# A change to a kernel

A Trainium2 kernel in raw Bass. Each change is traced through the code before it is run; then its result is given, and at the end why.

## The inputs

From the reference program:

~~~python
D_MODEL = 1024
BATCH = 1
SEQ = 256
DEPTH = 1
N_HEADS_A = 8
N_KV_HEADS_A = 2
HEAD_DIM_A = 64
IDX_HEADS = 8
IDX_DIM = 64
TOPK_MAX = 256
Q_BLOCK = 128
CONV_CH = 512
CONV_WIDTH = 31
N_MEM = 256
MEM_HEADS = 4
MEM_HEAD_DIM = 128
N_BRANCHES = 3
N_GROUPS = 4
EXPERTS_PER_GROUP = 8
N_EXPERTS = N_GROUPS * EXPERTS_PER_GROUP
TOP_K_INNER = 2
D_FF_EXPERT = 256
ROPE_THETA = 10000.0
EPS = 1e-6
SPLIT_SIZES = (
    N_HEADS_A * HEAD_DIM_A,
    N_KV_HEADS_A * HEAD_DIM_A,
    N_KV_HEADS_A * HEAD_DIM_A,
    IDX_HEADS * IDX_DIM,
    IDX_DIM,
    IDX_HEADS,
    2 * CONV_CH,
    MEM_HEADS * MEM_HEAD_DIM,
    N_BRANCHES * D_MODEL,
)
IN_COLS = sum(SPLIT_SIZES)
DEPTH_2 = 2
HEAD_DIM = 64
MIX_WIDTH = D_MODEL
ATT_Q_HEADS = (MIX_WIDTH // 2) // HEAD_DIM
ATT_KV_HEADS = 2
ATT_GROUP = ATT_Q_HEADS // ATT_KV_HEADS
ATT_WIDTH = ATT_Q_HEADS * HEAD_DIM
ATT_KV_WIDTH = ATT_KV_HEADS * HEAD_DIM
WINDOW = 128
BLOCK = 128
RWKV_HEADS = (MIX_WIDTH // 4) // HEAD_DIM
N_MOD = 9
def setup_inputs(seed=0):
    out = dict(first_inputs(seed))
    for name, value in second_inputs(seed + 1).items():
        if name != "x":
            out[name + "_2"] = value
    return out
def setup_inputs(seed=0):
    import zlib
    import numpy as np
    out = dict(_drawn_inputs(seed))
    spreads = {}
    factors = {'b_gate': 8.0,
     'ln_b': 4.933,
     'g_mem': 3.443,
     'g_qm': 8.0,
     'g_km': 3.572,
     'b_re': 8.0,
     'att_q_gain_2': 7.604,
     'att_k_gain_2': 7.569,
     'att_sinks_2': 12.271,
     'rwkv_w_w2_2': 8.0,
     'rwkv_a0_2': 3.63,
     'rwkv_a_w2_2': 4.054,
     'rwkv_k_k_2': 2.67,
     'rwkv_gn_w_2': 3.482,
     'rwkv_gn_b_2': 21.868}
    for name, (base, spread) in spreads.items():
        noise = np.random.default_rng([zlib.crc32(name.encode()), seed]).standard_normal(out[name].shape)
        drawn = base * np.exp(spread * noise) if base else spread * noise
        out[name] = __import__('jax').numpy.asarray(drawn.astype(out[name].dtype))
    for name, factor in factors.items():
        out[name] = (out[name] * factor).astype(out[name].dtype)
    return out
~~~

## The kernel

This version passes the check below. Parts that the changes do not touch are left out, as marked.

~~~python
import math
from contextlib import ExitStack
import numpy as np
import concourse.bass as bass
from concourse import mybir
P = 128
D = 1024
KD = D // P
T = 256
NT = T // P
EPS = 1e-6
NEG = -1e30
PAD = -3e38
TAKEN1 = 3e38
TAKEN2 = 2e38
TOPK = 64
HEADS = 8
N_EXP = 32
N_GROUP = 4
PER_GROUP = N_EXP // N_GROUP
TAPS = 31
LAYERS = 2
D_FF = 2816
CHUNK = 64
SLOTS = 6
SLAB = 2048
RING = 7
ADA_COLS = 576
ADA_SLABS = 9 * D // ADA_COLS
DECAY_C = math.exp(-0.5)
KK_SHIFT = 24
def _constants():
# ... lines 33 to 35 left out
    half = (p[:, None] // 64 == p[None, :] // 64).astype(np.float32)
# ... lines 37 to 59 left out
    reset = np.tile((np.arange(T) % CHUNK != 0).astype(np.float32), (P, 1))
# ... lines 61 to 67 left out
    at, where = 0, {}
    for name, v in parts.items():
        where[name] = (at, v.shape[1])
        at += v.shape[1]
    return np.ascontiguousarray(np.concatenate(list(parts.values()), axis=1)), where
ROWS_1 = [("g_mix", 8), ("g_mem", 8), ("g_ffn", 8), ("b_gate", 24), ("conv_b", 4), ("ln_g", 4),
          ("ln_b", 4), ("g_qa", 1), ("g_ka", 1), ("g_idx_k", 1), ("g_qm", 1), ("g_km", 1), ("c_2", 8)]
ROWS_2 = [("g_ffn1_2", 8), ("g_mix_2", 8), ("g_ffn2_2", 8), ("att_q_gain_2", 1), ("att_k_gain_2", 1),
          ("rwkv_mu_2", 8), ("rwkv_w0_2", 2), ("rwkv_a0_2", 2), ("rwkv_k_k_2", 2), ("rwkv_k_a_2", 2),
          ("rwkv_r_k_2", 2), ("rwkv_gn_w_2", 2), ("rwkv_gn_b_2", 2), ("conv_w_2", 6)]
SEMAPHORES = {
    "const_in": "constants", "x_in": "tokens", "mem_in": "memory tokens", "rows_in": "the small inputs",
    **{f"slab{s}_in": "a weight slab in this slot" for s in range(SLOTS)},
    "ada_in": "a slab of w_ada", "out_written": "the result is in DRAM",
    "for_act": "a product for ScalarE", "for_dve": "a product for VectorE",
    "read_by_act": "ScalarE has read one and written what came of it",
    "read_by_dve": "VectorE has read one and written what came of it",
    "up_done": "gate|up of 128 hidden features", "down_done": "a unit's part of the output",
    "comb_done": "an expert's combine weights on every partition", "ada_sum": "adaLN sums over partitions",
    "y_done": "the recurrence's output is complete",
    "act_step": "a step of its own chain", "params": "parameter columns", "c_act": "silu(c)",
    "sq": "four chunks of squares", "rs": "reciprocal norms", "ki_sq": "squares of the index key",
    "qka_sq": "squares of attention queries and key", "qkm_sq": "squares of memory queries and keys",
    "rl_ready": "rectified index logits", "glu_in": "conv value and gate", "att_exp": "exponentials and sums",
    "att_pT": "transposed probabilities", "oa_ready": "sparse attention output", "om_ready": "memory attention output",
    "swa_ready": "window attention output", "ob_ready": "conv branch output", "router_exp": "the router's exponentials",
# ... lines 94 to 119 left out
class Seen:
    def __init__(self):
        self.n, self.i, self.per, self.at = {}, None, {}, {}
    def __call__(self, name, k=1):
        self.n[name] = self.n.get(name, 0) + k
        if self.i is not None:
            return self.i * self.per[name] + self.n[name]
        return self.n[name]
    def enter(self, i, per):
        self.i, self.per, self.at = i, per, dict(self.n)
    def leave(self, turns):
        for name, v in self.n.items():
            grew = v - self.at.get(name, 0)
            if grew:
                assert grew == self.per[name], (name, grew, self.per[name])
                self.n[name] = self.at.get(name, 0) + grew * turns
        self.i = None
def build(nc, a, out, dbg=None):
    F = mybir.dt.float32
    ALU = mybir.AluOpType
    ACT = mybir.ActivationFunctionType
    AX = mybir.AxisListType.X
    _, CW = _constants()
    n_const = sum(w for _, w in CW.values())
    ctx = ExitStack()
    with ctx:
        def sb(name, shape):
            return ctx.enter_context(nc.sbuf_tensor(name, shape, F))
        S = {name: ctx.enter_context(nc.semaphore(name)) for name in SEMAPHORES}
        const = sb("const", [P, n_const])
        slab = [sb(f"slab{i}", [P, SLAB]) for i in range(SLOTS)]
# ... lines 151 to 153 left out
        b_ada = sb("b_ada", [P, LAYERS * 72])
        ada = sb("ada", [P, LAYERS * 72])
        brow = sb("brow", [1, 52])
        bbc = sb("bbc", [P, 52])
        router = sb("router", [P, KD, 36])
        lora_wa = sb("lora_wa", [P, LAYERS, T])
        lora_g = sb("lora_g", [P, LAYERS, T])
        c_act = sb("c_act", [P, KD])
        modg = sb("modg", [P, LAYERS * 6, KD])
        xT = sb("xT", [P, KD, T])
        hT = sb("hT", [P, KD, T])
        sq = sb("sq", [P, KD, T])
        rows = sq[:, :, :].rearrange("p a b -> p (a b)")[:, 0:5 * P].rearrange("p (a b) -> p a b", a=5)
        lnt = sb("lnt", [P, 512])
        rsB = sb("rsB", [P, 512])
        silu = sb("silu", [P, 2, T])
        gu = sb("gu", [P, 2, T])
        sel = sb("sel", [P, 2, T])
        combT = sb("combT", [P, T])
        tiny = sb("tiny", [P, 160])
        region_n = 25700
        region_at = (nc.sbuf_base + 31) // 32 * 32
        region = sb("region", [P, region_n])
        bank = [ctx.enter_context(nc.psum_tensor(f"bank{i}", [P, 512], F)) for i in range(8)]
        def C(name, lo=0, hi=None):
            at, w = CW[name]
            return const[:, at + lo:at + (w if hi is None else hi)]
        def layout(start, **sizes):
            views, at = {}, start
            for name, shape in sizes.items():
                n = int(np.prod(shape))
                v = region[:, at:at + n]
                if len(shape) == 2:
                    v = v.rearrange("p (a b) -> p a b", a=shape[0])
                elif len(shape) == 3:
                    v = v.rearrange("p (a b c) -> p a b c", a=shape[0], b=shape[1])
                views[name] = v
                at += n
            assert at <= region_n, at
            return views
        B1 = layout(0, qi=(4, T), ki=(T,), wi=(NT, 8), ka=(T,), kdup=(2, T), va=(NT, P), qa=(4, T),
                    u=(4, 30 + T), ug=(4, T), y=(4, T), qm=(4, T), km=(4, T), vm=(NT, 512),
                    memh=(8, T), gate=(24, T), oa=(4, T), score=(NT, T), pick=(NT, T), amask=(NT, T),
                    sc=(2, 512), pr=(2, 512), pT=(2, 512), tmp=(512,), tmp2=(512,))
        B1["om"], B1["ob"], B1["merged"] = B1["qi"], B1["ug"], B1["memh"]
        B1["rl"] = B1["sc"].rearrange("p a (b c) -> p a b c", b=2)
        xin = B1["gate"][:, 0:8, :].rearrange("p a b -> p (a b)").rearrange("p (t d) -> p t d", t=NT)
        memin = B1["gate"][:, 8:16, :].rearrange("p a b -> p (a b)").rearrange("p (t d) -> p t d", t=NT)
        memT = B1["gate"][:, 16:24, :]
        M = layout(0, ada_in=(KD, ADA_COLS), ada_acc=(2, ADA_COLS))
        FR = mybir.dt.float32r
        split_at = [region_at + 4 * (KD + 2) * ADA_COLS]
        def split(name, shape):
            t = nc.alloc_sbuf_tensor_at(name, [P, *shape], FR, offset=split_at[0])
            split_at[0] += 4 * int(np.prod(shape))
            assert split_at[0] <= region_at + 4 * region_n
            return t
        w_hi = [split(f"w_hi{x}", [SLAB]) for x in range(3)]
        w_lo = [split(f"w_lo{x}", [SLAB]) for x in range(3)]
        h_hi, h_lo = split("h_hi", [KD, T]), split("h_lo", [KD, T])
# ... lines 214 to 227 left out
        def par_at(name, layer=None):
            spec, tile = (ROWS_1, par1) if layer is None else (ROWS_2, par2)
            at = 0 if layer is None else layer * sum(n for _, n in ROWS_2)
            for nm, n in spec:
                if nm == name:
                    return tile, at, n
                at += n
            raise KeyError(name)
        def col(name, j=0, layer=None):
            tile, at, _ = par_at(name, layer)
            return tile[:, at + j:at + j + 1]
        ROUTE = {}
# ... lines 240 to 244 left out
        def route(name, t, n):
            at = ROUTE[name][0]
            return rscratch[:, t, at:at + n]
        def row_loads():
            at = 0
            for name, n in ROWS_1:
                yield from one_row(0, at, n, a[name][0])
                at += n
            at = 0
            for l in range(LAYERS):
                for name, n in ROWS_2:
                    src = a[name][l]
                    if len(src.shape) == 2:
                        src = src.rearrange("a b -> (a b)")
                    yield from one_row(1, at, n, src)
                    at += n
            yield rows[0:TAPS * 4, 2, :], a["conv_w"][0, :, 0, :].rearrange("k (c p) -> (k c) p", p=P)
            for l in range(LAYERS):
                yield rows[0:72, 3 + l, :], a["b_ada_2"][l].rearrange("(c p) -> c p", p=P)
                yield lora_wa[0:64, l, :], a["rwkv_w_w2_2"][l]
                yield lora_wa[64:128, l, :], a["rwkv_a_w2_2"][l]
                yield lora_g[:, l, :], a["rwkv_g_w2_2"][l]
            yield brow[0:1, 0:4], a["b_rg"]
            yield brow[0:1, 4:36], a["b_re"]
            yield brow[0:1, 36:52], a["att_sinks_2"].rearrange("(o l) h -> o (l h)", o=1)
            yield router[:, :, 0:4], a["w_rg"][0].rearrange("(k p) c -> p k c", p=P)
            yield router[:, :, 4:36], a["w_re"][0].rearrange("(k p) c -> p k c", p=P)
        def one_row(tile, at, n, src):
            if src.shape[0] == 64:
                for half in range(2):
                    yield rows[at:at + 1, tile, half * 64:half * 64 + 64], src.rearrange("(o p) -> o p", o=1)
            else:
                yield rows[at:at + n, tile, :], src.rearrange("(c p) -> c p", p=P)
        def b3(ap, n):
            return ap.unsqueeze(1).to_broadcast([ap.shape[0], n, ap.shape[1]])
# ... lines 280 to 284 left out
        GROUPS = [(t, h) for t in range(NT) for h in (0, 1, 4, 5)]
        MEM_GROUPS = [(t, h) for t in range(NT) for h in (0, 2)]
        @block.tensor
        def _(pe):
            w = Seen()
            n_slab = [0]
            made = {"lo0_ready": 0, "lo1_ready": 0, "lo2_ready": 0}
            def mm(o, lhsT, rhs, start=False):
                return nc.tensor.matmul(o, lhsT, rhs, start=start, stop=True, skip_group_check=True)
            def product(consumer):
                n = len(ring)
                if n >= RING:
                    who, k = ring[n - RING]
                    pe.wait_ge(S["read_by_" + who], k)
                b = n % RING
                ring.append((consumer, sum(r == consumer for r, _ in ring) + 1))
                (for_act if consumer == "act" else for_dve).append(b)
                return bank[b]
            def quiet():
                for who in ("act", "dve"):
                    k = sum(r == who for r, _ in ring)
                    if k:
                        pe.wait_ge(S["read_by_" + who], k)
            def arrive(k=16):
                s = n_slab[0] % SLOTS
                n_slab[0] += 1
                pe.wait_ge(S[f"slab{s}_in"], w(f"slab{s}_in", k))
                return slab[s]
            def used(name):
                count = {"for_act": len(for_act), "for_dve": len(for_dve), **made}
                slab_end.append((name, count[name]))
            def transpose(o, in_, last=None):
                k = in_.shape[0]
                return nc.tensor.transpose(o, in_, C("eye")[0:k, 0:k])
            def project(rhs, nblocks, consumer, kc=KD, k=16, first=None, per_slab=None):
                per = per_slab or SLAB // (kc * P)
                for b in range(nblocks):
# ... lines 322 to 324 left out
                    for j in range(kc):
                        if first and b == 0:
                            pe.wait_ge(S[first], w(first))
                        m = mm(ps[:, 0:T], s[:, j, (b % per) * P:(b % per + 1) * P], rhs[:, j, :], j == 0)
                    m.then_inc(S["for_" + consumer], 1)
                    if b % per == per - 1 or b == nblocks - 1:
                        used("for_" + consumer)
            def norm_sum(kc=KD):
                ps = product("act")
                for j in range(kc):
                    if j % 4 == 0:
                        pe.wait_ge(S["sq"], w("sq"))
                    m = mm(ps[:, 0:T], C("ones"), sq[:, j, :], j == 0)
                m.then_inc(S["for_act"], 1)
            def pair_sum(src, mat="half", consumer="act"):
                ps = product(consumer)
                n = src.shape[-1] if len(src.shape) == 2 else 2 * T
                mm(ps[:, 0:n], C(mat), src, True).then_inc(S["for_" + consumer], 1)
            def attend(groups, q, kdup, v, pr, pT, mem=False):
                width = [P * (t + 1) for t in range(NT)] if not mem else [T, T]
                for g in range(len(groups) + 1):
# ... lines 346 to 378 left out
            def mm3(o, hi, lo, x_hi, x_lo):
                mm(o, hi, x_hi)
                mm(o, hi, x_lo)
                return mm(o, lo, x_hi)
            def glu_unit(u, moe):
                if moe:
                    pe.wait_ge(S["sel"], w("sel"))
                    mm(bank[2][:, 0:T], C("ones")[0:N_EXP, :], sel[0:N_EXP, u, :], True).then_inc(S["comb_done"], 1)
                for j in range(2):
                    n_slab[0] += 1
# ... lines 389 to 409 left out
                used("lo2_ready")
            def glu(turns, tail, moe):
                quiet()
                glu_starts.append((n_slab[0], {f"slab{s}_in": w.n.get(f"slab{s}_in", 0) for s in range(SLOTS)}))
                for b in range(4, 8):
                    mm(bank[b][:, :], zero[:, 0:P], zero[:, :], True)
                for i in range(KD):
                    pe.wait_ge(S["h_split"], w("h_split"))
                if not moe:
                    w("hn", KD)
                at = n_slab[0]
                with pe.Fori(0, turns) as i:
                    n0, made0 = len(slab_end), dict(made)
                    w.enter(i, {"gu_ready": 4, "sel": 2, "ada_done": 1, "lo0_ready": 2, "lo1_ready": 2, "lo2_ready": 2})
                    for u in range(2):
                        glu_unit(u, moe)
                    if moe:
                        pe.wait_ge(S["ada_done"], w("ada_done"))
                        for b in range(9):
                            m = mm(bank[3][:, b:b + 1], ada_acc[:, b * P:(b + 1) * P], C("ones")[:, 0:1], b == 0)
                        m.then_inc(S["ada_sum"], 1)
                    w.leave(turns)
                n_slab[0] += 6 * (turns - 1)
                body = slab_end[n0:]
                for r in range(1, turns):
                    slab_end.extend((name, k + 2 * r) for name, k in body)
                for name in made:
                    made[name] = made0[name] + 2 * turns
                for u in range(tail):
                    glu_unit(u, moe)
                for n in range(at, n_slab[0]):
                    w(f"slab{n % SLOTS}_in", 16 if (n - at) % 3 == 2 else 32)
# ... lines 442 to 456 left out
            ps = product("act")
            mm(ps[:, 0:52], C("ones")[0:1, :], brow[0:1, :], True).then_inc(S["for_act"], 1)
            norm_sum()
            project(hT, 4, "act", first="hn")
# ... lines 461 to 566 left out
            for l in range(LAYERS):
                for part in range(2):
# ... lines 569 to 573 left out
                    V = B2
# ... lines 575 to 618 left out
                    for lev in range(6):
                        for g in range(2):
                            pe.wait_ge(S["off_ready"], w("off_ready"))
                            ps = product("act")
                            for x in range(4):
                                X = slice(x * P, (x + 1) * P)
                                m = mm(ps[:, X], V["off"][:, g, X], V["Tm"][:, g, X], x == 0)
                            m.then_inc(S["for_act"], 1)
                        for g in range(2):
                            pe.wait_ge(S["m1_ready"], w("m1_ready"))
                            if lev < 5:
                                ps = product("dve")
                                for x in range(4):
                                    X = slice(x * P, (x + 1) * P)
# ... lines 633 to 635 left out
                            for x in range(4):
                                X = slice(x * P, (x + 1) * P)
                                m = mm(ps[:, X], V["M1"][:, g, X], V["TT"][:, g, X], x == 0)
                            m.then_inc(S["for_dve"], 1)
                    for c4 in range(T // CHUNK):
# ... lines 641 to 645 left out
                        for h in range(4):
                            X = slice((2 * t + h // 2) * P, (2 * t + h // 2 + 1) * P)
# ... lines 648 to 659 left out
                        for h in range(4):
                            X = slice((2 * t + h // 2) * P, (2 * t + h // 2 + 1) * P)
# ... lines 662 to 673 left out
                        if c4 % 2:
                            for h in range(4):
                                X = slice((2 * t + h // 2) * P, (2 * t + h // 2 + 1) * P)
# ... lines 677 to 717 left out
        def _(act):
# ... lines 719 to 723 left out
            def tables(name):
                if table[0] != name:
                    nc.scalar.preload_act_table_set(name)
                    table[0] = name
            LNEXP, SIG, SILU = "natural_log_exp_and_others", "sigmoid_and_others", "silu_and_others"
            def take():
                act.wait_ge(S["for_act"], w("for_act"))
                return bank[next(banks)]
            def read(ins):
                ins.then_inc(S["read_by_act"], 1)
                w("read_by_act")
            def link(ins):
                ins.then_inc(S["act_step"], 1)
                act.wait_ge(S["act_step"], w("act_step"))
            def evac(dst, src_cols=None, func=ACT.Copy, shape=None, **kw):
                ps = take()
                src = ps[:, 0:src_cols or T]
                if shape:
                    src = src.rearrange("p (a b) -> p a b", a=shape)
                read(nc.scalar.activation(dst, src, func, **kw))
            def rsqrt_of(ps_ap, dst, scale, bias, sem=None):
                n = ps_ap.shape[-1]
                if "rs" in w.n:
                    act.wait_ge(S["rs"], w.n["rs"])
                w("rs")
                ins = nc.scalar.activation(lnt[:, 0:n], ps_ap, ACT.Ln, scale=scale, bias=bias)
                read(ins)
                act.wait_ge(S["read_by_act"], w.n["read_by_act"])
                if "rs" in started:
                    act.wait_ge(S["rs_used"], w("rs_used"))
                started.add("rs")
                nc.scalar.activation(dst, lnt[:, 0:n], ACT.Exp, scale=-0.5).then_inc(S[sem], 1)
            def squares(src, dst=None):
                n = src.shape[1]
                for x in range(0, n, 4):
                    nc.scalar.activation(sq[:, x:x + 4, :], src[:, x:x + 4, :], ACT.Square)\
                        .then_inc(S["sq"], 1)
            def norm(src, own=False, scale=1.0 / D, glu_next=False):
                if not own:
                    for i in range(KD):
# ... lines 764 to 772 left out
                return at
            def attend(groups, sc, pr, pT, o, sem, mem=False, sink=None):
                width = [P * (t + 1) for t in range(NT)] if not mem else [T, T]
                nm, rsum, es = tiny[:, 0:4], tiny[:, 4:8], tiny[:, 8:12]
# ... lines 777 to 810 left out
            def split_high(x, slot, k):
                act.wait_ge(S[f"slab{slot}_in"], w(f"slab{slot}_in", k))
                nc.scalar.activation(w_hi[x][:, :], slab[slot][:, :], ACT.Copy).then_inc(S[f"hi{x}_ready"], 1)
            def split_first():
                at, seen = starts.pop(0)
                for name, v in seen.items():
                    w.n[name] = v
                split_high(0, at % SLOTS, 32)
                split_high(1, (at + 1) % SLOTS, 32)
                return at
            def split_h():
                for j in range(KD):
                    act.wait_ge(S["hn"], w("hn"))
                    nc.scalar.activation(h_hi[:, j, :], hT[:, j, :], ACT.Copy).then_inc(S["h_high"], 1)
            def glu(at, turns, tail, moe):
                tables(SILU)
                split_high(2, (at + 2) % SLOTS, 16)
                def unit(u, pos, more, ada_src=None):
                    if moe:
                        if ada_src[1] is not None:
                            act.wait_ge(S["ada_step"], ada_src[1])
                        act.dma_start(M["ada_in"], ada_src[0].rearrange("(k p) c -> p k c", p=P)).then_inc(S["ada_in"], 16)
                    for j in range(2):
                        act.wait_ge(S["up_done"], w("up_done"))
                        nc.scalar.activation(silu[:, j, :], bank[j][:, 0:T], ACT.Silu)\
                            .then_inc(S["silu_ready"], 1)
                        if more:
                            split_high(j, (pos + j) % SLOTS, 32)
                    act.wait_ge(S["down_done"], w("down_done"))
                    if more:
                        split_high(2, (pos + 2) % SLOTS, 16)
                per = {"up_done": 4, "down_done": 2}
                per |= {f"slab{(at + x) % SLOTS}_in": (32, 32, 16)[x % 3] for x in range(6)}
                if not moe:
                    with act.Fori(0, turns) as i:
                        w.enter(i, per)
                        for u in range(2):
                            unit(u, at + 3 * (u + 1), True)
                        w.leave(turns)
                    unit(0, 0, False)
                    return
                half = turns // LAYERS
                for l in range(LAYERS):
                    def ada_src(i, u, l=l):
                        n = i * 16 + (l * half * 16 + u * 8)
                        return a["w_ada_2"][l][:, bass.ds(i * (2 * ADA_COLS) + u * ADA_COLS, ADA_COLS)], n
                    first = l == 0
                    last = l == LAYERS - 1
                    if first:
                        unit(0, at + 3, True, (ada_src(0, 0)[0], None))
                        unit(1, at + 6, True, ada_src(0, 1))
                    with act.Fori(int(first), half - int(last)) as i:
                        k = half - int(last) - int(first)
                        w.enter(i - 1 if first else i, per)
                        for u in range(2):
                            unit(u, at + 3 * (u + 1), True, ada_src(i, u))
                        w.leave(k)
                    if last:
                        unit(0, at + 3, True, ada_src(half - 1, 0))
                        unit(1, 0, False, ada_src(half - 1, 1))
            for n, (dst, src) in enumerate(row_loads()):
                act.dma_start(dst, src).then_inc(S["rows_in"], 16)
            act.wait_ge(S["const_in"], w("const_in", 16))
            for kc in range(0, KD, 2):
                evac(xT[:, kc:kc + 2, :].rearrange("p a b -> p (a b)"), 512)
            for kc in range(0, KD, 2):
                evac(memT[:, kc:kc + 2, :].rearrange("p a b -> p (a b)"), 512)
            for dst, n in ((par1, ROW_COUNTS[0]), (par2, ROW_COUNTS[1]), (taps, ROW_COUNTS[2]),
                           (b_ada[:, 0:72], 72), (b_ada[:, 72:144], 72), (bbc, 52)):
# ... lines 880 to 886 left out
            act.sem_inc(S["c_act"], 1)
# ... lines 888 to 967 left out
            for l in range(LAYERS):
                V = B2
# ... lines 970 to 1044 left out
            act.dma_start(out[0].rearrange("(t p) d -> p t d", p=P),
                          hT[:, :, :].rearrange("p a b -> p (a b)").rearrange("p (t d) -> p t d", t=NT))\
                .then_inc(S["out_written"], 16)
            act.wait_ge(S["out_written"], 16)
        @block.vector
        def _(dve):
            w = Seen()
            banks = iter(for_dve)
            V_ = nc.vector
            starts = [n for n, _ in glu_starts]
            def take():
                dve.wait_ge(S["for_dve"], w("for_dve"))
                return bank[next(banks)]
            def read(ins):
                ins.then_inc(S["read_by_dve"], 1)
                dve.wait_ge(S["read_by_dve"], w("read_by_dve"))
            def step(ins):
                ins.then_inc(S["dve_step"], 1)
                w("dve_step")
            def later(k=0):
                dve.wait_ge(S["dve_step"], w.n["dve_step"] - k)
            def link(ins):
                step(ins)
                later()
            def norm(src, gain, dst, sem="hn", bias=None, last_free=None, n=KD, own=False):
                dve.wait_ge(S["rs"], w("rs"))
                for j in range(n):
                    ins = V_.scalar_tensor_tensor(dst[:, j, :], src[:, j, :], gain(j), rsB[:, 0:T],
                                                  ALU.mult, ALU.mult)
                    if bias is None:
                        ins.then_inc(S[sem], 1)
                    else:
                        step(ins)
# ... lines 1078 to 1087 left out
            def split_low(x, n):
                dve.wait_ge(S[f"hi{x}_ready"], w(f"hi{x}_ready"))
                V_.tensor_tensor(w_lo[x][:, :], slab[n % SLOTS][:, :], w_hi[x][:, :].bitcast(F), ALU.subtract)\
                    .then_inc(S[f"lo{x}_ready"], 1)
            def split_h():
                for j in range(KD):
                    dve.wait_ge(S["h_high"], w("h_high"))
                    V_.tensor_tensor(h_lo[:, j, :], hT[:, j, :], h_hi[:, j, :].bitcast(F), ALU.subtract)\
                        .then_inc(S["h_split"], 1)
            def scale_rs(dst, gain_col, nb):
                dve.wait_ge(S["rs"], w("rs"))
                link(V_.scalar_tensor_tensor(dst, dst, gain_col, rsB[:, 0:nb * T].rearrange("p (a b) -> p a b", a=nb)
                                             if nb > 1 else rsB[:, 0:T], ALU.mult, ALU.mult))
                dve.sem_inc(S["rs_used"], 1)
            def rope(x, nb, tmp, tmp2):
                ps = take()
                cos, sin = C("cos"), C("sin")
                tv, t2 = tmp[:, 0:nb * T], tmp2[:, 0:nb * T]
                src = ps[:, 0:nb * T]
                if nb > 1:
                    cos, sin = b3(cos, nb), b3(sin, nb)
                    tv, t2, src = (v.rearrange("p (a b) -> p a b", a=nb) for v in (tv, t2, src))
                read(V_.tensor_tensor(tv, src, sin, ALU.mult))
                link(V_.tensor_tensor(t2, x, cos, ALU.mult))
                link(V_.tensor_tensor(x, tv, t2, ALU.add))
            def attend(groups, sc, pr, scale, mask, mem=False, sink=None):
                width = [P * (t + 1) for t in range(NT)] if not mem else [T, T]
                nm, rsum, es, rr = tiny[:, 0:4], tiny[:, 4:8], tiny[:, 8:12], tiny[:, 12:16]
# ... lines 1116 to 1140 left out
                                                  es[:, 2 * b:2 * b + 2], ALU.add))
                        link(V_.reciprocal(rr[:, 2 * b:2 * b + 2], rsum[:, 2 * b:2 * b + 2]))
                        for j in range(2):
                            p = pr[:, b, j * wd:(j + 1) * wd]
                            step(V_.tensor_scalar(p, p, rr[:, 2 * b + j:2 * b + j + 1], None, ALU.mult))
                        later()
                        dve.sem_inc(S["att_p"], 1)
            def glu(at, turns, tail, moe, gate):
                mine = (0,) if moe else (0, 1)
                def ada_ops(k0, k1, u):
                    for kc in range(k0, k1):
                        acc = M["ada_acc"][:, u, :]
                        if kc == 0:
                            dve.wait_ge(S["ada_in"], w("ada_in", 16))
                            ins = V_.tensor_scalar(acc, M["ada_in"][:, 0, :], c_act[:, 0:1], None, ALU.mult)
                        else:
                            ins = V_.scalar_tensor_tensor(acc, M["ada_in"][:, kc, :], c_act[:, kc:kc + 1], acc,
                                                          ALU.mult, ALU.add)
                        ins.then_inc(S["ada_step"], 1)
                        dve.wait_ge(S["ada_step"], w("ada_step"))
                def eye_col(e):
                    return const[0:N_EXP, bass.ds(CW["eye"][0] + e, 1)]
                def unit(i, u, pos, more):
                    if moe:
                        V_.tensor_scalar(sel[0:N_EXP, u, :], combT[0:N_EXP, :], eye_col(i * 2 + u), None, ALU.mult)\
                            .then_inc(S["sel"], 1)
                    for j in range(2):
                        dve.wait_ge(S["silu_ready"], w("silu_ready"))
                        if moe:
                            if j == 0:
                                dve.wait_ge(S["comb_done"], w("comb_done"))
                            V_.tensor_tensor(silu[:, j, :], silu[:, j, :], bank[2][:, 0:T], ALU.mult)\
                                .then_inc(S["gut"], 1)
                            dve.wait_ge(S["gut"], w("gut"))
                        V_.tensor_tensor(gu[:, j, :], silu[:, j, :], bank[j][:, T:2 * T], ALU.mult)\
                            .then_inc(S["gut"], 1)
                        dve.wait_ge(S["gut"], w("gut"))
                        V_.tensor_copy(gu_hi[:, j, :], gu[:, j, :]).then_inc(S["gut"], 1)
                        dve.wait_ge(S["gut"], w("gut"))
                        V_.tensor_tensor(gu_lo[:, j, :], gu[:, j, :], gu_hi[:, j, :].bitcast(F), ALU.subtract)\
                            .then_inc(S["gu_ready"], 1)
                        if more and j in mine:
                            split_low(j, pos + j)
                        if moe and u == 1 and j == 0:
                            ada_ops(0, 4, u)
                    if moe:
                        ada_ops(4 if u else 0, 8, u)
                        if u == 1:
                            dve.sem_inc(S["ada_done"], 1)
                            dve.wait_ge(S["ada_sum"], w("ada_sum"))
                            V_.tensor_tensor(ada[:, bass.ds(i * 9, 9)], bank[3][:, 0:9], b_ada[:, bass.ds(i * 9, 9)],
                                             ALU.add).then_inc(S["ada_ready"], 1)
                loop = turns if tail else turns - 1
                with dve.Fori(0, loop) as i:
                    w.enter(i, {"silu_ready": 4, "gut": 12 if moe else 8, "comb_done": 2, "ada_in": 32, "ada_step": 16,
                                "ada_sum": 1, "hi0_ready": 2, "hi1_ready": 2})
                    for u in range(2):
                        unit(i, u, at + 3 * (u + 1), True)
                    w.leave(loop)
                if tail:
                    unit(turns, 0, 0, False)
                else:
                    unit(turns - 1, 0, at + 3, True)
                    unit(turns - 1, 1, 0, False)
                dve.wait_ge(S["down_done"], w("down_done", 2 * turns + tail))
                if moe:
                    dve.wait_ge(S["ada_ready"], turns)
                for d in range(KD):
# ... lines 1209 to 1211 left out
                    else:
                        ins = V_.scalar_tensor_tensor(xT[:, d, :], ps, gate(d), xT[:, d, :], ALU.mult, ALU.add)
                    ins.then_inc(S["x_ready"], 1)
                dve.wait_ge(S["x_ready"], w("x_ready", KD))
            def zero_operand():
                link(V_.memset(lnt[:, :], 0.0))
                dve.sem_inc(S["zero"], 1)
# ... lines 1219 to 1307 left out
            def residual(gate):
                for d in range(KD):
                    ps = take()
                    if gate is None:
                        read(V_.tensor_tensor(xT[:, d, :], xT[:, d, :], ps[:, 0:T], ALU.add))
                    else:
                        read(V_.scalar_tensor_tensor(xT[:, d, :], ps[:, 0:T], gate(d), xT[:, d, :],
                                                     ALU.mult, ALU.add))
                    dve.sem_inc(S["x_ready"], 1)
                w("x_ready", KD)
# ... lines 1318 to 1368 left out
            read(V_.tensor_copy(combT[0:N_EXP, :], ps[0:N_EXP, 0:T]))
            dve.wait_ge(S["c_act"], w("c_act"))
            zero_operand()
            glu(at, N_EXP // 2, 0, True, None)
# ... lines 1373 to 1383 left out
            for l in range(LAYERS):
                V = B2
# ... lines 1386 to 1388 left out
                def flat(nm):
                    return V[nm].rearrange("p a b -> p (a b)")
# ... lines 1391 to 1442 left out
                step(V_.tensor_tensor(flat("be"), flat("csp"), flat("Winv"), ALU.mult))
# ... lines 1444 to 1538 left out
        def _(sp):
            w = Seen()
            n_slab = [0]
            def before(n):
                if n >= SLOTS:
                    name, k = slab_end[n - SLOTS]
                    sp.wait_ge(S[name], k)
            def load(src, view=None, first=True):
                n = n_slab[0]
                if first:
                    before(n)
                dst = slab[n % SLOTS]
                sp.dma_start(view(dst) if view else dst[:, :], src).then_inc(S[f"slab{n % SLOTS}_in"], 16)
            def done():
                n_slab[0] += 1
            def matrix(src, c0, cols, kc=KD, width=None):
                width = SLAB // kc
                for c in range(0, cols, width):
                    load(src[:, c0 + c:c0 + c + width].rearrange("(k p) c -> p k c", p=P),
                         lambda d: d[:, :].rearrange("p (k c) -> p k c", k=kc))
                    done()
            def glu_loads(w_up, w_down, f0, half, slot, waits):
                for x in range(3):
                    s = (slot + x) % SLOTS
                    if waits:
                        sp.wait_ge(S[waits[x][0]], waits[x][1])
                    if x < 2:
                        for ab in range(2):
                            src = w_up(ab * half, f0 + x * P)
                            dst = slab[s][:, :].rearrange("p (k c) -> p k c", k=KD)[:, :, ab * P:(ab + 1) * P]
                            sp.dma_start(dst, src).then_inc(S[f"slab{s}_in"], 16)
                    else:
                        sp.dma_start(slab[s][:, :].rearrange("p (j d) -> p j d", j=2), w_down(f0))\
                            .then_inc(S[f"slab{s}_in"], 16)
            def glu(turns, tail, up, down, half):
                n0 = n_slab[0]
                for u in range(2):
                    n = n0 + 3 * u
                    glu_loads(lambda ab, f, u=u: up(0, u, ab, f), lambda f, u=u: down(0, u, f), 0, half, n,
                              [slab_end[n + x - SLOTS] for x in range(3)])
                with sp.Fori(1, turns) as i:
                    for u in range(2):
                        n = n0 + 3 * u
                        waits = [(slab_end[n + x][0], (i - 1) * 2 + slab_end[n + x][1])
                                 for x in range(3)]
                        glu_loads(lambda ab, f, u=u: up(i, u, ab, f), lambda f, u=u: down(i, u, f), 0, half, n, waits)
                n_slab[0] += 6 * turns
                for u in range(tail):
                    n = n_slab[0]
                    glu_loads(lambda ab, f, u=u: up(turns, u, ab, f), lambda f, u=u: down(turns, u, f), 0, half, n,
                              [slab_end[n + x - SLOTS] for x in range(3)])
                    n_slab[0] += 3
# ... lines 1591 to 1608 left out
            def moe_up(i, u, ab, f):
                wv = a["w_up"][0].rearrange("e r c -> (e r) c")
                return wv[bass.ds(i * 2 * D + u * D, D), ab + f:ab + f + P].rearrange("(k p) c -> p k c", p=P)
            def moe_down(i, u, f):
                wv = a["w_down"][0].rearrange("e r c -> (e r) c")
                return wv[bass.ds(i * 512 + u * 256, 256), :].rearrange("(j p) d -> p j d", p=P)
            glu(N_EXP // 2, 0, moe_up, moe_down, 256)
            for l in range(LAYERS):
                def ffn(up_w, down_w):
                    def up(i, u, ab, f):
                        return up_w[:, bass.ds(i * 512 + (u * 256 + ab + f), P)].rearrange("(k p) c -> p k c", p=P)
                    def down(i, u, f):
                        rows_ = bass.ds(i * 512 + u * 256, 256)
                        return down_w[rows_, :].rearrange("(j p) d -> p j d", p=P)
                    glu(5, 1, up, down, D_FF)
# ... lines 1624 to 1631 left out
        def _(pool):
            w = Seen()
            def split_low(x, n):
                pool.wait_ge(S[f"hi{x}_ready"], w(f"hi{x}_ready"))
                nc.gpsimd.tensor_tensor(w_lo[x][:, :], slab[n % SLOTS][:, :], w_hi[x][:, :].bitcast(F), ALU.subtract)\
                    .then_inc(S[f"lo{x}_ready"], 1)
            def glu(at, turns, moe):
                mine = (1, 2) if moe else (2,)
                for x in mine:
                    split_low(x, at + x)
                if not moe:
                    w("hi1_ready", 2 * turns + 1)
                loop = turns - 1 if moe else turns
                with pool.Fori(0, loop) as i:
                    w.enter(i, {f"hi{x}_ready": 2 for x in mine})
                    for u in range(2):
                        for x in mine:
                            split_low(x, at + 3 * (u + 1) + x)
                    w.leave(loop)
                if moe:
                    for x in mine:
                        split_low(x, at + 3 + x)
            for n, (at, _) in enumerate(glu_starts):
                glu(at, N_EXP // 2 if n == 0 else 5, n == 0)
ROW_COUNTS = [sum(n for _, n in ROWS_1), LAYERS * sum(n for _, n in ROWS_2), TAPS * 4, 72, 72]
INPUTS = ["x", "mem", "g_mix", "w_in", "b_gate", "g_qa", "g_ka", "g_idx_k", "conv_w", "conv_b", "ln_g", "ln_b",
# ... lines 1658 to 1663 left out
def kernel(**inputs):
# ... lines 1665 to 1668 left out
    for name in INPUTS:
        v = np.ascontiguousarray(inputs[name])
        arrays["in_" + name] = v
        a[name] = nc.dram_tensor("in_" + name, v.shape, mybir.dt.from_np(v.dtype), kind="ExternalInput").ap()
    v = _constants()[0]
    arrays["in_const"] = v
    a["const"] = nc.dram_tensor("in_const", v.shape, mybir.dt.float32, kind="ExternalInput").ap()
    out = nc.dram_tensor("out_x", (1, T, D), mybir.dt.float32, kind="ExternalOutput").ap()
# ... lines 1677 to 1680 left out
~~~

## The check

Each version is built for the chip and then run in the instruction-level simulator with its race detector on. The run must end, and the outputs must be finite and agree with the reference within bounds. A version can fail by a data race, a semaphore race, a deadlock, NaN or inf, wrong values, a read of memory that it has not written, or a refusal by the build. The simulator fills memory that was never written with NaN and refuses most reads of bytes that still belong to an earlier tile.

## Change 1, to the kernel above

~~~diff
--- before.py
+++ after.py
@@ -78,7 +78,7 @@
 SEMAPHORES = {
     "const_in": "constants", "x_in": "tokens", "mem_in": "memory tokens", "rows_in": "the small inputs",
     **{f"slab{s}_in": "a weight slab in this slot" for s in range(SLOTS)},
-    "ada_in": "a slab of w_ada", "out_written": "the result is in DRAM",
+    "ada_in0": "an even slab of w_ada", "ada_in1": "an odd one", "out_written": "the result is in DRAM",
     "for_act": "a product for ScalarE", "for_dve": "a product for VectorE",
     "read_by_act": "ScalarE has read one and written what came of it",
     "read_by_dve": "VectorE has read one and written what came of it",
@@ -161,6 +161,7 @@
         c_act = sb("c_act", [P, KD])
         modg = sb("modg", [P, LAYERS * 6, KD])
         xT = sb("xT", [P, KD, T])
+        hT_at = nc.sbuf_base
         hT = sb("hT", [P, KD, T])
         sq = sb("sq", [P, KD, T])
         rows = sq[:, :, :].rearrange("p a b -> p (a b)")[:, 0:5 * P].rearrange("p (a b) -> p a b", a=5)
@@ -201,6 +202,8 @@
         memin = B1["gate"][:, 8:16, :].rearrange("p a b -> p (a b)").rearrange("p (t d) -> p t d", t=NT)
         memT = B1["gate"][:, 16:24, :]
         M = layout(0, ada_in=(KD, ADA_COLS), ada_acc=(2, ADA_COLS))
+        assert KD * ADA_COLS <= 2 * KD * T + 512
+        ada_in = (M["ada_in"], nc.alloc_sbuf_tensor_at("ada_odd", [P, KD, ADA_COLS], F, offset=hT_at)[:, :, :])
         FR = mybir.dt.float32r
         split_at = [region_at + 4 * (KD + 2) * ADA_COLS]
         def split(name, shape):
@@ -825,17 +828,20 @@
             def glu(at, turns, tail, moe):
                 tables(SILU)
                 split_high(2, (at + 2) % SLOTS, 16)
-                def unit(u, pos, more, ada_src=None):
-                    if moe:
-                        if ada_src[1] is not None:
-                            act.wait_ge(S["ada_step"], ada_src[1])
-                        act.dma_start(M["ada_in"], ada_src[0].rearrange("(k p) c -> p k c", p=P)).then_inc(S["ada_in"], 16)
+                def load_ada(l, i, u, used=None):
+                    if used is not None:
+                        act.wait_ge(S["ada_step"], used)
+                    cols = a["w_ada_2"][l][:, bass.ds(i * (2 * ADA_COLS) + u * ADA_COLS, ADA_COLS)]
+                    act.dma_start(ada_in[u], cols.rearrange("(k p) c -> p k c", p=P)).then_inc(S[f"ada_in{u}"], 16)
+                def unit(u, pos, more, ada=None):
                     for j in range(2):
                         act.wait_ge(S["up_done"], w("up_done"))
                         nc.scalar.activation(silu[:, j, :], bank[j][:, 0:T], ACT.Silu)\
                             .then_inc(S["silu_ready"], 1)
                         if more:
                             split_high(j, (pos + j) % SLOTS, 32)
+                        if ada and j == 0:
+                            load_ada(*ada)
                     act.wait_ge(S["down_done"], w("down_done"))
                     if more:
                         split_high(2, (pos + 2) % SLOTS, 16)
@@ -850,24 +856,20 @@
                     unit(0, 0, False)
                     return
                 half = turns // LAYERS
+                load_ada(0, 0, 0)
+                unit(0, at + 3, True, (0, 0, 1))
+                unit(1, at + 6, True, (0, 1, 0, 8))
                 for l in range(LAYERS):
-                    def ada_src(i, u, l=l):
-                        n = i * 16 + (l * half * 16 + u * 8)
-                        return a["w_ada_2"][l][:, bass.ds(i * (2 * ADA_COLS) + u * ADA_COLS, ADA_COLS)], n
-                    first = l == 0
-                    last = l == LAYERS - 1
-                    if first:
-                        unit(0, at + 3, True, (ada_src(0, 0)[0], None))
-                        unit(1, at + 6, True, ada_src(0, 1))
-                    with act.Fori(int(first), half - int(last)) as i:
-                        k = half - int(last) - int(first)
-                        w.enter(i - 1 if first else i, per)
-                        for u in range(2):
-                            unit(u, at + 3 * (u + 1), True, ada_src(i, u))
+                    start = 1 if l == 0 else 0
+                    k = half - 1 - start
+                    with act.Fori(start, half - 1) as i:
+                        w.enter(i - start if start else i, per)
+                        unit(0, at + 3, True, (l, i, 1, i * 16 + 16 * half * l))
+                        unit(1, at + 6, True, (l, i + 1, 0, i * 16 + 16 * half * l + 8))
                         w.leave(k)
-                    if last:
-                        unit(0, at + 3, True, ada_src(half - 1, 0))
-                        unit(1, 0, False, ada_src(half - 1, 1))
+                    n = 16 * (half * (l + 1) - 1)
+                    unit(0, at + 3, True, (l, half - 1, 1, n))
+                    unit(1, at + 6, l < LAYERS - 1, (l + 1, 0, 0, n + 8) if l < LAYERS - 1 else None)
             for n, (dst, src) in enumerate(row_loads()):
                 act.dma_start(dst, src).then_inc(S["rows_in"], 16)
             act.wait_ge(S["const_in"], w("const_in", 16))
@@ -1147,23 +1149,24 @@
                         dve.sem_inc(S["att_p"], 1)
             def glu(at, turns, tail, moe, gate):
                 mine = (0,) if moe else (0, 1)
+                A1, A2 = 3, 5
                 def ada_ops(k0, k1, u):
                     for kc in range(k0, k1):
                         acc = M["ada_acc"][:, u, :]
                         if kc == 0:
-                            dve.wait_ge(S["ada_in"], w("ada_in", 16))
-                            ins = V_.tensor_scalar(acc, M["ada_in"][:, 0, :], c_act[:, 0:1], None, ALU.mult)
+                            dve.wait_ge(S[f"ada_in{u}"], w(f"ada_in{u}", 16))
+                            ins = V_.tensor_scalar(acc, ada_in[u][:, 0, :], c_act[:, 0:1], None, ALU.mult)
                         else:
-                            ins = V_.scalar_tensor_tensor(acc, M["ada_in"][:, kc, :], c_act[:, kc:kc + 1], acc,
+                            ins = V_.scalar_tensor_tensor(acc, ada_in[u][:, kc, :], c_act[:, kc:kc + 1], acc,
                                                           ALU.mult, ALU.add)
                         ins.then_inc(S["ada_step"], 1)
                         dve.wait_ge(S["ada_step"], w("ada_step"))
                 def eye_col(e):
                     return const[0:N_EXP, bass.ds(CW["eye"][0] + e, 1)]
+                def select(e, u):
+                    V_.tensor_scalar(sel[0:N_EXP, u, :], combT[0:N_EXP, :], eye_col(e), None, ALU.mult)\
+                        .then_inc(S["sel"], 1)
                 def unit(i, u, pos, more):
-                    if moe:
-                        V_.tensor_scalar(sel[0:N_EXP, u, :], combT[0:N_EXP, :], eye_col(i * 2 + u), None, ALU.mult)\
-                            .then_inc(S["sel"], 1)
                     for j in range(2):
                         dve.wait_ge(S["silu_ready"], w("silu_ready"))
                         if moe:
@@ -1181,18 +1184,25 @@
                             .then_inc(S["gu_ready"], 1)
                         if more and j in mine:
                             split_low(j, pos + j)
+                        if moe and more and j == 0:
+                            select(i * 2 + u + 1, 1 - u)
                         if moe and u == 1 and j == 0:
-                            ada_ops(0, 4, u)
+                            ada_ops(A1, A2, 1)
                     if moe:
-                        ada_ops(4 if u else 0, 8, u)
-                        if u == 1:
+                        if u == 0:
+                            ada_ops(0, KD, 0)
+                            ada_ops(0, A1, 1)
+                        else:
+                            ada_ops(A2, KD, 1)
                             dve.sem_inc(S["ada_done"], 1)
                             dve.wait_ge(S["ada_sum"], w("ada_sum"))
                             V_.tensor_tensor(ada[:, bass.ds(i * 9, 9)], bank[3][:, 0:9], b_ada[:, bass.ds(i * 9, 9)],
                                              ALU.add).then_inc(S["ada_ready"], 1)
                 loop = turns if tail else turns - 1
+                if moe:
+                    select(0, 0)
                 with dve.Fori(0, loop) as i:
-                    w.enter(i, {"silu_ready": 4, "gut": 12 if moe else 8, "comb_done": 2, "ada_in": 32, "ada_step": 16,
+                    w.enter(i, {"silu_ready": 4, "gut": 12 if moe else 8, "comb_done": 2, "ada_in0": 16, "ada_in1": 16, "ada_step": 16,
                                 "ada_sum": 1, "hi0_ready": 2, "hi1_ready": 2})
                     for u in range(2):
                         unit(i, u, at + 3 * (u + 1), True)
~~~

### Trace

1. The hunks in order:
   - SEMAPHORES: `ada_in` becomes `ada_in0` and `ada_in1`.
   - `hT_at = nc.sbuf_base` is taken before `hT`.
   - `ada_in` is now a pair: `M["ada_in"]` in the region, and `ada_odd` placed at `hT_at`.
   - ScalarE `glu`: `load_ada` issues slabs one unit ahead, after the first silu of a unit. The loops are re-cut.
   - VectorE `glu`: `select` moves ahead by one unit, and `ada_ops` is split 8+3 in unit 0 and 2+3 in unit 1.
   - VectorE `w.enter`: `ada_in0` and `ada_in1` count 16 each per turn.

2. Which bytes does `ada_odd` cover? It takes 8*576 = 4608 floats, 18432 bytes. `hT` is 2048 floats, `sq` 2048 and `lnt` 512, allocated in that order, so the span ends with `lnt` and `rsB` is untouched. `xT` is 8192 bytes just before, so `sbuf_base` is at the same alignment that `xT` started with. The assert holds with equality. No space grows.

3. Who still uses `hT`, `sq` and `lnt` when the first odd slab lands? ScalarE issues that DMA in `unit(0, ..., (0, 0, 1))` after `act.wait_ge(S["up_done"], ...)` for j = 0. TensorE reaches that product only after eight waits on `h_split`. VectorE increments that after each read of `hT`, and each of those follows ScalarE's `h_high`. The reads of `sq` by `norm_sum` and the zeroing of banks 4 to 7 are earlier on TensorE, and the Trainium skill states that matmuls start and complete in program order. So the printed readers have finished.

4. `lnt` is also the zero operand: `V_.memset(lnt[:, :], 0.0)`. The printed TensorE uses of `zero` are the four matmuls at the start of `glu`, before the loop. `mm3` never passes `start`, so banks 0 and 1 must be cleared in some way in the left-out part of `glu_unit`. Whether that uses `zero` or a `start=True` product is not printed. If it read `zero` in every unit, the odd slab would race with it. The printed lines do not show such a read, so this remains a risk, not a finding.

5. The slab order on ScalarE, with `turns` = 16 and `half` = 8:
   - Prologue: even slab 0 with no wait, at the place where the passing code issued its first. Unit 0 of turn 0 loads odd slab 0, and unit 1 loads even slab 1 after `ada_step` 8.
   - Layer 0 loop: i = 1 to 6. At i = 3, odd slab 3 waits for 48 and even slab 4 for 56.
   - Turn 7: n = 112. Odd slab 7 waits for 112, then layer 1's even slab 0 for 120.
   - Layer 1 loop: i = 0 to 6. At i = 0 the waits are 128 and 136.
   - Last turn: n = 240. Odd slab 7 waits for 240, and the last unit loads nothing and splits nothing.

   That gives 1 + 6 + 1 + 7 + 1 = 16 turns. The last column is 7*1152 + 576 + 576 = 9216 = 9*1024, in bounds.

6. Are these waits the right ones for the buffers? VectorE's steps in turn i are 16i+1 to 16i+8 on the even slab, then 16i+9 to 16i+16 on the odd slab. The even buffer is free at 16i+8 and the odd one at 16(i+1). Both match, and each VectorE step increments on completion and is waited on.

7. The `Seen` counts on ScalarE: each pair of units waits `up_done` 4 times, `down_done` 2 times and each slab slot once. Positions `at + 3` and `at + 6` cover six slots. `w.enter(i - 1)` for the loop from 1, and i for the loop from 0, give the right base after straight-line turns. On VectorE, kc = 0 occurs once for each u, so each new semaphore grows 16 and `ada_step` grows 3 + 8 + 2 + 3 = 16. `leave` is satisfied.

8. Can one increment serve another DMA's wait? Each parity has its own semaphore. A second load on one parity is issued only after `ada_step` shows that VectorE consumed the first, which was after its full 16. Two in-flight DMAs never share a semaphore, which is the hazard the Trainium skill's DMA page warns of.

9. Does the earlier wait form a cycle? In unit 0, VectorE needs the odd slab for `ada_ops(0, A1, 1)`. ScalarE issued it after j = 0, with 16i already reached because TensorE's turn i follows `ada_done` of turn i-1. In unit 1, ScalarE waits for 16i+8. VectorE reaches that in unit 0 with both silu products already delivered and the even slab loaded a turn before; it does not need ScalarE's later splits for it. The final `ada_ops(A2, KD, 1)` needs nothing new. No cycle.

10. `select` counts: one before the loop, 30 in fifteen turns, one in `unit(turns - 1, 0, ...)`, 32 in all, as TensorE waits for 32. Indices run to 31 and the last unit makes none. In a unit u the write goes to `sel[:, 1 - u]`, which TensorE read in the previous unit; VectorE waited for `comb_done` there. For the first write to slot 1 there is no reader.

11. The old position of `select` also kept the next combine product out of bank 2 until VectorE had finished the previous unit. What holds it now? TensorE consumes `gu_ready` 4 times per turn. VectorE raises the second of a unit only after its j = 1 read of `bank[2]`, with a wait on `gut`. TensorE's body is left out in part, but the down product needs both `gu` halves and `used("lo2_ready")` closes the unit after it. The next combine matmul comes later in TensorE's order. Bank 2 is kept safe by that chain.

12. `ada_acc` and bank 3: VectorE now begins `ada_acc[:, 1, :]` in unit 0. TensorE's reading of the previous turn's sums ended before `ada_sum`, which VectorE waits on at the end of unit 1. `ada_done` still follows all 16 waited steps. These accesses are ordered.

13. After the experts, VectorE has consumed every odd slab before `x_ready`. ScalarE's squares follow `x_ready`, and the new norms rewrite `sq`, `lnt` and `hT` after that. The stale slab has no printed reader.

14. Operands: a DMA issued from ScalarE into SBUF, and VectorE reads of SBUF at partition 0, are legal. One added semaphore is small against the 256 on the core, of which some are reserved, though the full list is not printed.

15. Weighing: counts, buffers and ordering all close. The riskiest access is the odd DMA over `hT`, `sq` and `lnt`. The wait on `up_done` closes it for all printed readers. The remaining doubt is a possible use of `zero` inside the left-out lines of `glu_unit`, which would show as a data race. The forecast is a pass.

Verdict before the run: it passes the check (chance of passing: 71 in 100).

### Result

The version passed the check.

## Why change 1 passed

A near version failed with a semaphore race:

~~~text
SemaphoreRace: DVE (I-7835) waits for semaphore $110 ada_in >= 16, which can be met by Activation (I-5615) (incremented it to 16) and also by Activation (I-5620) (incremented it to 32): on hardware the wait may pass after either.
~~~

From that version to this one (the hunks that bear on the fault; 2 others are left out):

~~~diff
--- before.py
+++ after.py
@@ -79,5 +79,5 @@
     "const_in": "constants", "x_in": "tokens", "mem_in": "memory tokens", "rows_in": "the small inputs",
     **{f"slab{s}_in": "a weight slab in this slot" for s in range(SLOTS)},
-    "ada_in": "a slab of w_ada", "out_written": "the result is in DRAM",
+    "ada_in0": "an even slab of w_ada", "ada_in1": "an odd one", "out_written": "the result is in DRAM",
     "for_act": "a product for ScalarE", "for_dve": "a product for VectorE",
     "read_by_act": "ScalarE has read one and written what came of it",
@@ -833,5 +833,5 @@
                         act.wait_ge(S["ada_step"], used)
                     cols = a["w_ada_2"][l][:, bass.ds(i * (2 * ADA_COLS) + u * ADA_COLS, ADA_COLS)]
-                    act.dma_start(ada_in[u], cols.rearrange("(k p) c -> p k c", p=P)).then_inc(S["ada_in"], 16)
+                    act.dma_start(ada_in[u], cols.rearrange("(k p) c -> p k c", p=P)).then_inc(S[f"ada_in{u}"], 16)
                 def unit(u, pos, more, ada=None):
                     for j in range(2):
@@ -1150,9 +1150,10 @@
             def glu(at, turns, tail, moe, gate):
                 mine = (0,) if moe else (0, 1)
+                A1, A2 = 3, 5
                 def ada_ops(k0, k1, u):
                     for kc in range(k0, k1):
                         acc = M["ada_acc"][:, u, :]
                         if kc == 0:
-                            dve.wait_ge(S["ada_in"], w("ada_in", 16))
+                            dve.wait_ge(S[f"ada_in{u}"], w(f"ada_in{u}", 16))
                             ins = V_.tensor_scalar(acc, ada_in[u][:, 0, :], c_act[:, 0:1], None, ALU.mult)
                         else:
@@ -1194,6 +1200,8 @@
                                              ALU.add).then_inc(S["ada_ready"], 1)
                 loop = turns if tail else turns - 1
+                if moe:
+                    select(0, 0)
                 with dve.Fori(0, loop) as i:
-                    w.enter(i, {"silu_ready": 4, "gut": 12 if moe else 8, "comb_done": 2, "ada_in": 32, "ada_step": 16,
+                    w.enter(i, {"silu_ready": 4, "gut": 12 if moe else 8, "comb_done": 2, "ada_in0": 16, "ada_in1": 16, "ada_step": 16,
                                 "ada_sum": 1, "hi0_ready": 2, "hi1_ready": 2})
                     for u in range(2):
~~~

The place most likely to break is the loading ahead. `load_ada(0, 0, 0)` and then `unit(0, at + 3, True, (0, 0, 1))` issue two slab DMAs, and the second carries no `ada_step` wait, so both can be in flight before VectorE reaches its first wait.

The near version sent both increments to `ada_in`. Its message says the DVE wait for 16 could be met by I-5615 (to 16) and also by I-5620 (to 32). These are likely the even and the odd slab of turn 0. The rule is in the message. The Trainium skill's DMA page gives the chip's reason: with one semaphore for two DMAs in flight, early engine completions of the second can fill the count of the first, so each in-flight slot needs its own semaphore.

Here `.then_inc(S[f"ada_in{u}"], 16)` and `dve.wait_ge(S[f"ada_in{u}"], w(f"ada_in{u}", 16))` keep the parities apart. Within one parity, the `used` value holds the next load back until VectorE has passed the previous wait: 16i for odd slab i, 16i + 8 for the next even slab.

The passing kernel could use one `ada_in` because `act.wait_ge(S["ada_step"], ada_src[1])` stood before every load but the first, so only one was ever in flight. A chip run of this version is not run.

The trace in hindsight. The forecast was right. Step 8 decided it, with the thresholds recounted in steps 5 and 6: 16 turns, 48 and 56 at i = 3, 112 and 120 at the end of layer 0, 240 in the last turn. All recount correctly.

Step 4 left open a read of `zero` in the left-out part of `glu_unit`. The passing run reports no race with the odd slab there. Step 11 rested on the left-out down product for bank 2, and step 3 on the unprinted increment of `up_done`. The run reports no fault at either, in the simulator only.

To carry over. When a change issues a DMA ahead while the previous one may still be in flight, check that the two do not share a completion semaphore on which a wait can be met by one and also by the other, and that each reuse of one semaphore is ordered after the consumer's earlier wait or after the increments which that wait counted.
